# A change to a kernel

A Trainium2 kernel in raw Bass. Each change is traced through the code before it is run; then its result is given, and at the end why.

## The inputs

From the reference program:

~~~python
D_MODEL = 1024
BATCH = 1
SEQ = 512
DEPTH = 2
GRID_W = 64
CTX_LEN = 256
EPS = 1e-6
N_MOD = 6
F32 = jnp.float32
SSD_HEADS = 8
SSD_HEAD_DIM = 64
SSD_INNER = SSD_HEADS * SSD_HEAD_DIM
SSD_GROUPS = 2
SSD_STATE = 64
SSD_CONV_W = 3
SSD_CHUNK = 128
SSD_CONV_DIM = SSD_INNER + 2 * SSD_GROUPS * SSD_STATE
DIFF_HEADS = 4
DIFF_QK_DIM = 32
DIFF_V_DIM = 2 * DIFF_QK_DIM
DIFF_INNER = DIFF_HEADS * DIFF_V_DIM
MLA_HEADS = 4
MLA_Q_LORA = 192
MLA_KV_LORA = 128
MLA_NOPE = 64
MLA_ROPE = 32
MLA_V = 64
MLA_INNER = MLA_HEADS * MLA_V
MIX_WIDTH = SSD_INNER + DIFF_INNER + MLA_INNER
SSD_COLS = 2 * SSD_INNER + 2 * SSD_GROUPS * SSD_STATE + 2 * SSD_HEADS
DIFF_COLS = 3 * DIFF_HEADS * DIFF_V_DIM
MLA_COLS = MLA_Q_LORA + MLA_KV_LORA + MLA_ROPE
IN_COLS = SSD_COLS + DIFF_COLS + MLA_COLS
N_EXPERTS = 16
EC_CAPACITY = 2
EXPERT_FF = 1024
ROPE_BASE = 10000.0
Q_BLOCK = 128
kernel_name = 'hybrid_ssd_diffattn_mla_ecmoe_dit'
~~~

The reference program's inputs, by name, type and shape:

~~~text
x: float32 [1, 512, 1024]
c: float32 [1, 1024]
ctx: float32 [1, 256, 1024]
c_ctx: float32 [1024]
ada_w: float32 [2, 1024, 6144]
ada_b: float32 [2, 6144]
norm_mix_pre: float32 [2, 1024]
norm_mix_post: float32 [2, 1024]
norm_ffn_pre: float32 [2, 1024]
norm_ffn_post: float32 [2, 1024]
w_in: float32 [2, 1024, 2416]
ssd_conv_w: float32 [2, 3, 768]
ssd_conv_b: float32 [2, 768]
ssd_a_log: float32 [2, 2, 8]
ssd_dt_bias: float32 [2, 2, 8]
ssd_d: float32 [2, 8]
ssd_norm: float32 [2, 512]
diff_lam_q1: float32 [2, 32]
diff_lam_k1: float32 [2, 32]
diff_lam_q2: float32 [2, 32]
diff_lam_k2: float32 [2, 32]
diff_subln: float32 [2, 64]
mla_q_norm: float32 [2, 192]
mla_w_q_up: float32 [2, 192, 384]
mla_kv_norm: float32 [2, 128]
mla_w_kv_up: float32 [2, 128, 512]
w_out: float32 [2, 1024, 1024]
router_w: float32 [2, 1024, 16]
router_b: float32 [2, 16]
w_gate: float32 [2, 16, 1024, 1024]
w_up: float32 [2, 16, 1024, 1024]
w_down: float32 [2, 16, 1024, 1024]
~~~

## The kernel

This version passes the check below. Parts that the changes do not touch are left out, as marked.

~~~python
import itertools
import math
from contextlib import ExitStack
import numpy as np
import concourse.bass as bass
from concourse import mybir
ALU = mybir.AluOpType
ACT = mybir.ActivationFunctionType
F32 = mybir.dt.float32
U32 = mybir.dt.uint32
AX_X = mybir.AxisListType.X
P = 128
D = 1024
KD = D // P
DEPTH = 2
CTX, SEQ, GRID_W = 256, 512, 64
TOK = CTX + SEQ
# ... lines 18 to 22 left out
SI = SH * SP
CONV_T = (SI + 2 * SG * SN) // P
DH, DQ, DV = 4, 32, 64
MH, MQL, MKL, MN, MR, MV = 4, 192, 128, 64, 32, 64
MQK = MN + MR
# ... lines 28 to 42 left out
XRING = [RING + EXTRA] * (DEPTH - 1) + [len(LAST_HOMES)]
# ... lines 44 to 58 left out
def constants():
# ... lines 60 to 66 left out
    inv = np.float32(10000.0) ** (-np.arange(q, dtype=np.float32) / np.float32(q))
    pos = np.arange(SEQ)
    for p in range(P):
        d = p % DQ
        where = (pos // GRID_W if d < DQ // 2 else pos % GRID_W).astype(np.float32)
        ang = where * inv[d % q]
# ... lines 73 to 109 left out
def n_keys(t):
    return (CT if t < CT else NT) * P
# ... lines 112 to 115 left out
def job_plan():
    at, n = {}, 0
    for l in range(DEPTH):
        q = len(query_tiles(l))
        first = [("hc", 2), ("kc", 1), ("vc", 1), ("lc", 1), ("hl", 4)] if l else [("par", 1), ("ada0", 4), ("h", NT)]
        for name, c in [*first,
                        ("qk", 4), ("rot", 4), ("v", 1 if l else 2), ("datt", 4 * DH * q + (1 if l else 2)),
                        ("pre", 6), ("mq", 3), ("mrot", 2), ("mk", 2), ("mv", 2),
                        ("matt", 5 * MH // 2 * q + 1),
# ... lines 125 to 131 left out
    return at
def last_gate_job(l, s):
    return JOBS[l, "gf"] + 2 * s
def first_latents(l):
    return JOBS[l, "lc"] if l else JOBS[l, "datt"] + diff_jobs(DH * len(query_tiles(l)))["latents", 0, 0]
def diff_jobs(n):
    order = [("score", 0, 0), ("score", 0, 1), ("block", 0, 0)] + [("latents", 0, 0)] * (n == DH * NT)
# ... lines 139 to 146 stand in the diff
    share = {6: ((0, 4, 3, 1, 0, 0), (2, 3, 2, 1, 0, 0), (2, 3, 2, 1, 0, 0), (2, 2, 1, 1, 1, 1)),
             4: ((0, 3, 3, 2), (2, 2, 2, 2), (2, 2, 2, 2), (2, 2, 2, 2))}[n // DH][h]
    return (2 + h, sum(share[:i]), sum(share[:i + 1])) if share[i] else None
def latent_pair_steps(i, n):
    return [(6, (n - 1) // 2 + 2)[i] + k for k in range(4)] if i < 2 else [n] * 4
def pair_jobs(n):
    order = [("score", 0), ("block", 0), ("score", 1)]
    for u in range(2 * n):
        order += [("score", u + 2)] * (u + 2 < 2 * n) + [("turn", u)]
        order += [("value", u // 2 - 1)] * (u >= 2 and u % 2 == 0)
    order.append(("value", n - 1))
    return {job: i for i, job in enumerate(order)}
def ada_job(l, part, b):
    if part == 1:
        if b == 0:
            return JOBS[l, "datt"] + diff_jobs(DH * len(query_tiles(l)))["block", 0, 0]
        return JOBS[l, "pre"] + (1, 3, 5)[b - 1]
    if part == 2:
        if b == 0:
            return JOBS[l, "matt"] + pair_jobs(MH // 2 * len(query_tiles(l)))["block", 0]
# ... lines 167 to 180 left out
def tail_job(base, n, kind, i):
    order, early = [("mix", 0)], n == NT
    for c in range(n):
        order += [("mix", c + 1)] * (c + 1 < n) + [("ctx", 0), ("ctx", 1)] * (early and c == 4) + [("out", c)]
        order += [("turn", c - 1)] * (c >= 1) + [("ctx", 2)] * (early and c == 4)
    order.append(("turn", n - 1))
    return base + order.index((kind, i))
# ... lines 188 to 203 left out
def finished_gates(l, i):
    return [z for turn in Z_TURNS[l].get(i, ()) for z, part in turn if part == Z_PARTS - 1]
def norm_columns(tiles):
    return SG * tiles[0], len(tiles), SG * (tiles[-1] - tiles[0]) if len(tiles) > 1 else SG
def completed(c, q):
    step = {t: [q.index(t)] for t in q}
    for _, n, t in chunks():
        if t in q:
            step[t].append(n)
# ... lines 213 to 215 left out
def expert_blocks(l):
# ... lines 217 to 223 left out
    order, let_go = [], []
# ... lines 225 to 240 left out
class Slots:
    def __init__(self, ps, s_full, s_free, first):
        self.ps, self.s_full, self.s_free, self.first = ps, s_full, s_free, first
    def tile(self, j):
        return self.ps[j % NSLOT]
    def fill(self, j):
        return self.s_full[j % NSLOT], 1
    def free(self, j):
        return self.s_free[j % NSLOT], 1
    def filled(self, j, turn=0):
        return self.s_full[j % NSLOT], turn + (j // NSLOT + 1)
    def freed(self, j, turn=0):
        return self.s_free[j % NSLOT], turn + (j // NSLOT + 1)
    def empty(self, j, turn=0):
        return (self.s_free[j % NSLOT], turn + j // NSLOT) if j >= NSLOT else self.first
# ... lines 256 to 264 left out
def build(nc, T, out):
    JOB = JOBS
    with ExitStack() as ctx:
# ... lines 268 to 272 left out
        X = sb("resid", NT * D)
# ... lines 274 to 290 left out
        nmax, esum, rcol = sb("nmax", 8), sb("esum", 8), sb("rcol", 16)
        acol = sb("acol", 16)
        lam = sb("lam", 136)
# ... lines 294 to 302 left out
        J = Slots(ps, [sem(f"ps_full{i}") for i in range(NSLOT)], [sem(f"ps_free{i}") for i in range(NSLOT)],
                  (s_load, 16 * N_FIRST))
# ... lines 305 to 307 left out
        S = {n: sem(n) for n in [
            "aff_ctx", "gates_ctx", "rows_ctx", "choice_turned", "gate_used", "sums_full",
            "silu_ready", "mod_rows", "xn_ready", "h_by_dve", "h_by_act", "lam_dots", "lam_exps", "qk_roped", "late_keys0", "late_keys1", "mla_filled", "mla_copied",
            "negmax", "prob_ready", "o_ss", "o_rstd", "lat_ss", "lat_rstd", "lat_scaled", "kr_ready", "kr_all",
            "q_roped", "conv_mid", "xbc_ready", "dt_exp", "dt_w", "dt_ln", "neg_a", "la_ready",
            "dt_neg", "turned_cums", "spread_cums", "decayed",
# ... lines 314 to 329 left out
        def Xt(t):
            return X[:, t * D:(t + 1) * D]
        def ar(at, n):
            assert at + n <= arena_cols, (at, n)
            return A[:, at:at + n]
        def view(ap, **kw):
            (k, n), = kw.items()
            return ap.rearrange(f"p ({k} n) -> p {k} n", **{k: n})
        def spread(ap, n, axis, shape):
            return ap.unsqueeze(axis).to_broadcast(shape)
        hT = view(ar(0, KD * TOK), k=KD)
        a0 = KD * TOK
        matt = view(ar(a0, NT * 256), t=NT)
        mlaT = view(ar(a0 + NT * 256, 2 * TOK), k=2)
        a1 = a0 + NT * 512
        xn = [ar(a1 + i * D, D) for i in range(2)]
        junk = ar(a1 + 2 * D, D)
        QK = view(ar(a1, 4 * TOK), m=4)
        V = view(ar(a1 + 4 * TOK, NT * 256), t=NT)
# ... lines 349 to 355 stand in the diff
        QT, KT = view(ar(a1, MH * TOK), h=MH), view(ar(a1 + MH * TOK, MH * TOK), h=MH)
        VM = view(ar(a1 + 2 * MH * TOK, NT * 256), t=NT)
        a3 = a1 + 2 * MH * TOK + NT * 256
        MT = [view(ar(21952, 2 * MLA_COLS), t=2)]
        MT += [view(X[:, DH * TOK + 2 * i * MLA_COLS:DH * TOK + 2 * (i + 1) * MLA_COLS], t=2) for i in range(1, NT // 2)]
        msq = view(ar(a1, NT * (MQL + MKL)), t=NT)
        cq0, cq1, ckv = (ar(a3 + NT * MLA_COLS + i * TOK, TOK) for i in range(3))
# ... lines 363 to 365 left out
        QR = ar(a3 + NT * MLA_COLS + 3 * TOK, TOK)
        def xr(at, n):
            assert at + n <= NT * D, (at, n)
            return X[:, at:at + n]
        XC = 640 + SG
        XB = view(xr(0, CONV_T * TOK), m=CONV_T)
        XT = view(ar(a1, NT * XC), t=NT)
        ZS = ar(a1 + NT * XC, NT * SI)
        Y = view(ar(a1 + NT * (XC + SI), NT * SI), t=NT)
        a5 = a1 + NT * (XC + 2 * SI)
# ... lines 376 to 390 left out
        mixT = [view(ar(a1 + i * D, D), k=KD) for i in range(2)]
        GB = [ar(a1 + (2 + i) * D, D) for i in range(2)]
        diag = [view(ar(i * D, D), k=KD) for i in range(2)]
        rn, rn2 = ar(a1 + 10 * D, D), ar(a1 + 11 * D, D)
# ... lines 395 to 443 left out
        def expert_block(l, n):
            b, turn = n % XRING[l], n // XRING[l] + 1
# ... lines 446 to 581 left out
        def _(pool):
# ... lines 583 to 615 left out
            for l in range(DEPTH):
                phase()
                if l == 0:
# ... lines 619 to 622 left out
                    for l1 in range(DEPTH):
                        for t in query_tiles(l1):
                            pool.dma_start(sum_hbm[l1][t * P:(t + 1) * P, :].rearrange("p (a n) -> p a n", n=256),
                                           zero.unsqueeze(1).to_broadcast([P, 4, 256])).then_inc(s_fzero, 16)
# ... lines 627 to 644 left out
                for i in range(NT):
# ... lines 646 to 649 left out
                    for n in (2 * i, 2 * i + 1):
# ... lines 651 to 656 left out
                        pool.tensor_tensor(view(XW[n % 2], h=SH), view(XT[:, t, 0:SI], h=SH),
                                           w.unsqueeze(2).to_broadcast([P, SH, SP]), ALU.mult).then_inc(S["xw_ready"], 1)
# ... lines 659 to 712 left out
        def _(act):
# ... lines 714 to 727 left out
            def copy_out(dst, src, j, func=ACT.Copy, scale=1.0):
                act.wait_ge(*J.filled(j))
                act.activation(dst, src, func, scale=scale).then_inc(*J.free(j))
# ... lines 731 to 743 left out
            def rows_out(l, part):
# ... lines 745 to 748 left out
                else:
                    act.wait_ge(*J.filled(j))
                    act.activation(dst, J.tile(j)[:, 0:BLK], ACT.Copy).then_inc(*J.free(j))
            def columns_out(l, part):
                j = ada_job(l, part, 3)
                act.wait_ge(*J.filled(j))
                act.activation(mraw[:, 32 * part:32 * part + 32].rearrange("p (b c s) -> p b c s", b=4, s=2),
                               J.tile(j)[:, BLK:BLK + 32].rearrange("p (c b s) -> p b c s", c=4, s=2), ACT.Copy)\
                    .then_inc(*J.free(j))
# ... lines 758 to 772 left out
            def context_latents_out(l):
# ... lines 774 to 777 left out
                act.activation(MT[0][:, :, lc:MLA_COLS], two[:, :, lc:MLA_COLS], ACT.Copy).then_inc(*J.free(j))
# ... lines 779 to 801 left out
            for l in range(DEPTH):
# ... lines 803 to 811 left out
                act.activation(lam[:, 132:134], lam[:, 128:130], ACT.Exp).then_inc(S["lam_exps"], 1)
                tq = q[0] * P
                for m in range(4):
# ... lines 815 to 819 left out
                    ins.then_inc(*J.free(j))
                for i, (t0, n) in enumerate(((CT, NT - CT),) if l else ((0, 4), (4, 2))):
                    copy_out(V[:, t0:t0 + n, :].rearrange("p t n -> p (t n)"), J.tile(jb("v") + i)[:, 0:256 * n], jb("v") + i)
                if l:
                    act.wait_ge(s_xst, 16 * nq)
                nu = DH * nq
                dorder = diff_jobs(nu)
                def unit(kind, u, m=0):
                    return jb("datt") + dorder[kind, u, m]
                def map_exps(u):
                    nk = n_keys(q[u % nq])
                    if u >= 2:
                        act.wait_ge(*J.filled(unit("turn", u - 2)))
                    for m in range(2):
                        j, c = unit("score", u, m), 2 * (u % 2) + m
                        act.wait_ge(*a.next(S["negmax"]))
                        act.activation(PD[u % 2][m][:, 0:nk], J.tile(j)[:, 0:nk], ACT.Exp,
                                       bias=nmax[:, c:c + 1], accum_out=esum[:, c:c + 1]).then_inc(*J.free(j))
                def latents_out(t):
                    home = J.tile(unit("value", 0))[:, 512:1024]
# ... lines 840 to 845 stand in the diff
                    context_latents_out(l)
                map_exps(1)
                for u in range(nu):
# ... lines 849 to 863 stand in the diff
                    j = latent_job(l, i)
                    act.wait_ge(*J.filled(j))
                    v4 = J.tile(j)[:, :].rearrange("p (b q n) -> p b q n", b=2, q=4)
                    for s, (dst, r0, r1, col) in enumerate(((cq0, 0, P, R_QN), (cq1, 0, MQL - P, R_QN + 1),
                                                            (ckv, 0, P, R_KVN), (KT[:, 0, :], MN, MQK, None))):
                        if s < 2 and latent_start(l, i):
                            continue
# ... lines 871 to 873 left out
                    ins.then_inc(*J.free(j))
                def heads_out(dst, j, p, c0, scale):
# ... lines 876 to 879 left out
                    ins.then_inc(*J.free(j))
# ... lines 881 to 883 left out
                rsqrt(rstd[:, 4 * q[0]:4 * NT], ssum[:, 4 * q[0]:4 * NT], DV, S["o_rstd"])
# ... lines 885 to 889 left out
                copy_out(QR[:, CTX:TOK], J.tile(jb("mq"))[:, CTX:TOK], jb("mq"), scale=MQK ** -0.5)
# ... lines 891 to 895 left out
                for i, (t0, n) in enumerate(((0, 4), (4, 2))):
                    copy_out(VM[:, t0:t0 + n, :].rearrange("p t n -> p (t n)"), J.tile(jb("mv") + i)[:, 0:256 * n],
                             jb("mv") + i)
                np_ = MH // 2 * nq
                order = pair_jobs(np_)
                def pair(kind, i):
                    return jb("matt") + order[kind, i]
                def turned_probs(u):
                    nk = n_keys(q[u // 2 % nq])
                    if u >= 4:
                        act.wait_ge(*J.filled(pair("value", u // 2 - 2)))
                    copy_out(PT_m[u % 4][:, 0:nk], J.tile(pair("turn", u))[:, 0:nk], pair("turn", u))
                def exponentials(u):
                    nk, j, c = n_keys(q[u // 2 % nq]), pair("score", u), u % 3
                    if u >= 3:
                        act.wait_ge(*J.filled(pair("turn", u - 3)))
                    act.wait_ge(*a.next(S["negmax"]))
                    act.activation(PM[c][:, 0:nk], J.tile(j)[:, 0:nk], ACT.Exp, bias=nmax[:, c:c + 1],
                                   accum_out=esum[:, c:c + 1]).then_inc(*J.free(j))
# ... lines 915 to 951 left out
                act.activation(CR, J.tile(jb("acT"))[:, 0:TOK], ACT.Identity, bias=K[:, K_SEG + 4:K_SEG + 5],
                               scale=K[:, K_SEG + 5:K_SEG + 6]).then_inc(*J.free(jb("acT")))
                act.wait_ge(*J.filled(jb("acT") + 1))
                act.activation(CL, J.tile(jb("acT") + 1)[:, 0:TOK], ACT.Identity, bias=K[:, K_SEG + 5:K_SEG + 6],
                               scale=K[:, K_SEG + 6:K_SEG + 7]).then_inc(*J.free(jb("acT") + 1))
# ... lines 957 to 959 left out
                copy_out(ZS[:, 0:SI], J.tile(jb("z0"))[:, 0:SI], jb("z0"))
                for t in range(NT):
                    n = XC if t in q else 640
                    copy_out(XT[:, t, 0:n], J.tile(jb("xT") + t)[:, 0:n], jb("xT") + t)
# ... lines 964 to 1015 left out
                for s in range(streams(l)):
                    copy_out(GB[s], J.tile(jb("gm") + s)[:, :], jb("gm") + s)
                act.wait_ge(*J.filled(jb("rb")))
                act.activation(rbias[0:NE, :], J.tile(jb("rb"))[0:NE, 0:2], ACT.Copy).then_inc(*J.free(jb("rb")))
# ... lines 1020 to 1031 left out
                def logits_out(i):
                    act.wait_ge(S["routed"], stored(l) - nq + i + 1)
                    act.activation(lgT[:, q[i] * P:(q[i] + 1) * P], J.tile(tail("turn", i))[:, 0:P], ACT.Copy)\
                        .then_inc(*J.free(tail("turn", i)))
                copy_out(rrow, J.tile(jb("rb") + 1)[:, 0:2 * NE], jb("rb") + 1)
# ... lines 1037 to 1092 left out
                if not ctx_on:
# ... lines 1094 to 1096 left out
                    ins.then_inc(*J.free(jb("gf")))
# ... lines 1098 to 1100 left out
                if ctx_on:
                    copy_out(GBf[l][1], J.tile(last_gate_job(l, 1))[:, :], last_gate_job(l, 1))
# ... lines 1103 to 1116 left out
                def context_turned_out():
# ... lines 1118 to 1122 left out
                    ins.then_inc(*J.free(j))
                def latents_turned_out(b):
# ... lines 1125 to 1128 left out
                    ins.then_inc(*J.free(j))
                if ctx_on:
# ... lines 1131 to 1136 left out
                    copy_out(GBf[l][0], J.tile(last_gate_job(l, 0))[:, :], last_gate_job(l, 0))
# ... lines 1138 to 1147 left out
                    ins.then_inc(*J.free(j))
# ... lines 1149 to 1155 left out
        def _(dve):
# ... lines 1157 to 1165 left out
            def parameters(l):
                j, pc = JOB[l, "par"], par_l[l]
                dve.wait_ge(*J.filled(j))
                dve.tensor_copy(pc, J.tile(j)[:, 0:P]).then_inc(*J.free(j))
# ... lines 1170 to 1173 left out
            def rows_added(l, part, b):
                j, dst = ada_job(l, part, b), mrow[(3 * l + part) % 2][:, :]
                dve.wait_ge(*J.freed(rows_job(l, part, b - 1)))
                if b < 3:
                    dve.wait_ge(*J.filled(j))
                    TT(dst, J.tile(j)[:, 0:BLK], dst, ALU.add).then_inc(*J.free(j))
# ... lines 1180 to 1199 left out
            for l in range(DEPTH):
# ... lines 1201 to 1205 left out
                if l == 0:
                    parameters(0)
                    rows_added(0, 0, 1)
                    for t in range(NT):
# ... lines 1210 to 1212 left out
                        dve.tensor_copy(hT[:, :, t * P:(t + 1) * P], view(J.tile(turn_job(t))[:, :], k=KD))\
                            .then_inc(*J.free(turn_job(t)))
# ... lines 1215 to 1225 left out
                for i in range(2):
                    c = B_LAM + 64 * i
                    ins = TT(lam[:, 32 * i:32 * i + 32], rw[:, c:c + 32], rw[:, c + 32:c + 64], ALU.mult)
                ins.then_inc(dve_step, 1)
                dve.wait_ge(*v.next(dve_step))
                dve.tensor_reduce(lam[:, 128:130], view(lam[:, 0:64], a=2), AX_X, ALU.add).then_inc(S["lam_dots"], 1)
                dve.wait_ge(*v.next(S["lam_exps"]))
                TT(lam[:, 134:135], lam[:, 133:134], lam[:, 132:133], ALU.subtract).then_inc(dve_step, 1)
                dve.wait_ge(*v.next(dve_step))
                dve.tensor_scalar(lam[:, 135:136], lam[:, 134:135], -LINIT[l], None, ALU.add).then_inc(dve_step, 1)
                dve.wait_ge(*v.next(dve_step))
                for m in range(4):
# ... lines 1238 to 1242 left out
                    TT(rope_t[1], J.tile(j)[:, 0:SEQ], kc(K_SIN, SEQ), ALU.mult).then_inc(*J.free(j))
# ... lines 1244 to 1252 left out
                nu = DH * nq
                dorder = diff_jobs(nu)
                def unit(kind, u, m=0):
                    return jb("datt") + dorder[kind, u, m]
                def map_maxima(u):
                    nk = n_keys(q[u % nq])
                    for m in range(2):
                        j, c = unit("score", u, m), 2 * (u % 2) + m
                        dve.wait_ge(*J.filled(j))
                        if nk > 512:
                            dve.wait_ge(*v.next(S[f"late_keys{m}"]))
                        if u >= 2:
                            dve.wait_ge(*J.freed(unit("score", u - 2, m)))
# ... lines 1266 to 1289 stand in the diff
                        dve.wait_ge(*J.freed(first_latents(l)))
                    else:
                        dve.wait_ge(*v.next(S["mla_copied"], 2))
                    lc = latent_start(l, i)
                    TT(s2[:, :, lc:MQL + MKL], m2[:, :, lc:MQL + MKL], m2[:, :, lc:MQL + MKL], ALU.mult).then_inc(dve_step, 1)
                    dve.wait_ge(*v.next(dve_step))
                def latents_summed(i):
# ... lines 1297 to 1301 left out
                def latents_scaled(i):
                    m2, two = MT[i], slice(2 * i, 2 * i + 2)
                    dve.wait_ge(*v.next(S["lat_rstd"]))
                    if not latent_start(l, i):
                        TT(m2[:, :, 0:MQL], m2[:, :, 0:MQL], rstd[:, two].unsqueeze(2).to_broadcast([P, 2, MQL]), ALU.mult)
                    TT(m2[:, :, MQL:MQL + MKL], m2[:, :, MQL:MQL + MKL],
                       rstd[:, 8 + 2 * i:10 + 2 * i].unsqueeze(2).to_broadcast([P, 2, MKL]), ALU.mult)\
                        .then_inc(S["lat_scaled"], 1)
                map_maxima(0)
                diff_weigh(0)
                map_maxima(1)
                for u in range(nu + 1):
                    if u + 2 < nu:
# ... lines 1315 to 1330 stand in the diff
                                  AX_X, ALU.add).then_inc(S["o_ss"], 1)
                rows_added(l, 1, 1)
                dve.wait_ge(*v.next(S["o_rstd"]))
                for t in q:
                    o = matt[:, t, 0:256].rearrange("p (h n) -> p h n", h=DH)
                    TT(o, o, rstd[:, 4 * t:4 * t + 4].unsqueeze(2).to_broadcast([P, DH, DV]), ALU.mult)
                rows_added(l, 1, 2)
# ... lines 1338 to 1345 left out
                TT(lat, J.tile(j)[R, 0:SEQ], K[R, K_SIN:K_SIN + SEQ], ALU.mult).then_inc(*J.free(j))
# ... lines 1347 to 1354 left out
                TT(QR[:, CTX:TOK], J.tile(j)[:, 0:SEQ], kc(K_SIN, SEQ), ALU.mult).then_inc(*J.free(j))
# ... lines 1356 to 1361 left out
                order = pair_jobs(np_)
                def pair(kind, i):
                    return jb("matt") + order[kind, i]
                def probabilities(u):
                    nk, c = n_keys(q[u // 2 % nq]), u % 3
                    dve.wait_ge(*J.freed(pair("score", u)))
                    dve.reciprocal(rcol[:, c:c + 1], esum[:, c:c + 1]).then_inc(dve_step, 1)
                    dve.wait_ge(*v.next(dve_step))
                    dve.tensor_scalar(PM[c][:, 0:nk], PM[c][:, 0:nk], rcol[:, c:c + 1], None, ALU.mult)\
                        .then_inc(S["prob_ready"], 1)
                def maximum(u):
                    nk, c, j = n_keys(q[u // 2 % nq]), u % 3, pair("score", u)
# ... lines 1374 to 1376 left out
                    dve.tensor_reduce(nmax[:, c:c + 1], J.tile(j)[:, 0:nk], AX_X, ALU.max, negate=True)\
                        .then_inc(S["negmax"], 1)
                def pair_out(i):
                    j, t = pair("value", i), q[i % nq]
                    dve.wait_ge(*J.filled(j))
                    dve.tensor_copy(mlaT[:, i // nq, t * P:(t + 1) * P], J.tile(j)[:, 0:P]).then_inc(*J.free(j))
                maximum(0)
                maximum(1)
                for u in range(2 * np_ + 3):
# ... lines 1386 to 1389 left out
                    if u >= 3 and u % 2:
                        pair_out(u // 2 - 1)
# ... lines 1392 to 1394 left out
                TT(view(dts[0], t=NT), view(DTV, t=NT),
                   rw[:, B_DTB:B_DTB + 16].unsqueeze(1).to_broadcast([P, NT, 16]), ALU.add).then_inc(dve_step, 1)
# ... lines 1397 to 1424 left out
                for m in range(CONV_T):
# ... lines 1426 to 1437 left out
                    ins.then_inc(*J.free(j))
# ... lines 1439 to 1449 left out
                dve.tensor_copy(TOT, J.tile(j)[:, 96:192]).then_inc(*J.free(j))
# ... lines 1451 to 1458 left out
                TT(dq.rearrange("p t (g h) -> p t g h", g=SG), dtq.rearrange("p t (g h) -> p t g h", g=SG),
                   XT[:, t0:NT, 640:XC].unsqueeze(3).to_broadcast([P, nq, SG, HPG]), ALU.mult).then_inc(dve_step, 1)
                dve.wait_ge(*v.next(dve_step))
                TT(dq, dq, rw[:, B_DSK:B_DSK + SH].unsqueeze(1).to_broadcast([P, nq, SH]), ALU.add).then_inc(dve_step, 1)
# ... lines 1463 to 1488 left out
                def diagonal(s):
                    TT(diag[s], ident.unsqueeze(1).to_broadcast([P, KD, P]),
                       cGm[:, :, s].unsqueeze(2).to_broadcast([P, KD, P]), ALU.mult).then_inc(S["diag_ready"], 1)
# ... lines 1492 to 1495 left out
                def recur(n):
# ... lines 1497 to 1514 left out
                    if c:
                        et, hv = ET[:, (2 * t + d) * HPG:(2 * t + d + 1) * HPG], view(HS[d], h=HPG)
                        TT(hv, hv, et.unsqueeze(2).to_broadcast([P, HPG, SP]), ALU.mult).then_inc(dve_step, 1)
# ... lines 1518 to 1561 left out
                def normed_out(i):
                    dve.wait_ge(*J.filled(tail("turn", i)))
                    if i >= 2:
                        dve.wait_ge(S["routed"], stored(l) - nq + i - 1)
                    dve.tensor_copy(fT[i % 2], J.tile(tail("turn", i))[:, :]).then_inc(S["ft_ready"], 1)
                def mixed_out(i):
# ... lines 1568 to 1571 left out
                    TT(mixT[i % 2][:, 0:6, :], view(J.tile(j)[:, 0:6 * P], k=6),
                       fac[:, 0:6].unsqueeze(2).to_broadcast([P, 6, P]), ALU.mult).then_inc(*J.free(j))
                n0, px = l * NE, expert_banks(l)
                def modulated_rows(x, dst, src, n, parts, s, turned, done):
                    dve.wait_ge(S[turned], n0 + x + 1)
                    x4 = dst.rearrange("p (c h n) -> p c h n", h=parts, n=n)
                    TT(x4, src.rearrange("p (c h n) -> p c h n", h=parts, n=n),
                       cF[:, :, s].rearrange("p (h c) -> p c h", h=parts).unsqueeze(3)
                       .to_broadcast([P, KD // parts, parts, n]), ALU.mult).then_inc(dve_step, 1)
                    dve.wait_ge(*v.next(dve_step))
                    TT(x4, x4, mod3[:, 24:32, s].rearrange("p (h c) -> p c h", h=parts).unsqueeze(3)
                       .to_broadcast([P, KD // parts, parts, n]), ALU.add).then_inc(S[done], 1)
# ... lines 1584 to 1593 left out
                def affinities(g, n, done):
                    e4 = ex[:, 0:6 * NE].rearrange("p (a g n) -> p a g n", a=2, g=3)[:, :, g:g + n, :]
                    top, tot, inv = (ssum[:, c:c + 6].rearrange("p (a g) -> p a g", a=2)[:, :, g:g + n] for c in (32, 40, 48))
                    dve.tensor_reduce(top, e4, AX_X, ALU.max).then_inc(dve_step, 1)
                    dve.wait_ge(*v.next(dve_step))
                    TT(e4, e4, top.unsqueeze(3).to_broadcast([P, 2, n, NE]), ALU.subtract).then_inc(S["shifted"], 1)
# ... lines 1600 to 1602 left out
                    dve.reciprocal(inv, tot).then_inc(dve_step, 1)
                    dve.wait_ge(*v.next(dve_step))
                    TT(e4, e4, inv.unsqueeze(3).to_broadcast([P, 2, n, NE]), ALU.mult).then_inc(S[done], 1)
# ... lines 1606 to 1615 left out
                def context_affinities():
# ... lines 1617 to 1621 left out
                    ins.then_inc(*J.free(j))
                    dve.wait_ge(*J.freed(j))
                    affinities(2, 1, "aff_ctx")
                def context_choice():
                    j, lanes = tail("ctx", 1), slice(0, NE)
                    dve.wait_ge(*J.filled(j))
                    dve.tensor_copy(aT_c[0][lanes, :], J.tile(j)[lanes, 0:256]).then_inc(*J.free(j))
# ... lines 1629 to 1635 left out
                def context_rows():
# ... lines 1637 to 1639 left out
                    dve.tensor_copy(row_gate[:, NE:2 * NE], J.tile(j)[:, 64:64 + NE]).then_inc(*J.free(j))
# ... lines 1641 to 1648 left out
                for i, t in enumerate(q):
# ... lines 1650 to 1653 left out
                    dve.scalar_tensor_tensor(rn2, J.tile(j)[:, :], rstd[:, t:t + 1], GB[1 if t < CT else 0],
                                             ALU.mult, ALU.mult).then_inc(*J.free(j))
# ... lines 1656 to 1690 left out
                ins.then_inc(*J.free(jb("lg")))
# ... lines 1692 to 1725 left out
                for e in range(NE):
                    if ctx_on and e == NE - 1:
                        for s in (1, 0):
                            TT(diagf[s], ident.unsqueeze(1).to_broadcast([P, KD, P]),
                               cGf[:, :, s].unsqueeze(2).to_broadcast([P, KD, P]), ALU.mult).then_inc(S["diag_ready"], 1)
                    if ctx_on and e:
                        hidden_ctx(e)
                    if not ctx_on and e == NE - 1:
# ... lines 1734 to 1737 left out
                        TT(last_diag, ident.unsqueeze(1).to_broadcast([P, KD, P]),
                           cGf[:, :, 0].unsqueeze(2).to_broadcast([P, KD, P]), ALU.mult).then_inc(S["diag_ready"], 1)
# ... lines 1740 to 1758 left out
                def context_turned_out():
# ... lines 1760 to 1763 left out
                    ins.then_inc(*J.free(j))
                def latents_turned_out(b):
# ... lines 1766 to 1769 left out
                    ins.then_inc(*J.free(j))
# ... lines 1771 to 1779 left out
                if ctx_on:
# ... lines 1781 to 1793 left out
                    dve.tensor_copy(V[:, 0:CT, :].rearrange("p t n -> p (t n)"), J.tile(j)[:, 0:256 * CT]).then_inc(*J.free(j))
# ... lines 1795 to 1800 left out
        def _(pe):
# ... lines 1802 to 1807 left out
            def arrived(j, turn=0):
                pe.wait_ge(ring_full[j % RING], turn + (j // RING + 1) * 16)
                return ringv(j)
            def feature_major(j, w, col, n, t0=0, ready=None):
                pe.wait_ge(*J.empty(j))
# ... lines 1813 to 1820 left out
            def token_major(j, w, tiles, n, stride, at=0):
                pe.wait_ge(*J.empty(j))
# ... lines 1823 to 1828 left out
            def turn_tile(j, src, n=KD):
                pe.wait_ge(*J.empty(j))
                o = J.tile(j)
                for k in range(n):
                    ins = pe.transpose(o[:, k * P:(k + 1) * P], src(k), ident)
                ins.then_inc(*J.fill(j))
            def block_rows(l, part, b, first=None):
                j, n = ada_job(l, part, b), block_base(l) + ada_load(part, b)
                alone = not (l and part == 0)
                if not first:
                    if alone or b == 0:
                        pe.wait_ge(*J.empty(j))
# ... lines 1841 to 1862 left out
            def gate_rows(j, dg):
                pe.wait_ge(*w_.next(S["diag_ready"]))
                pe.wait_ge(*J.empty(j))
# ... lines 1866 to 1870 left out
            def parameters_turned(l):
                j = JOB[l, "par"]
                pe.wait_ge(*J.empty(j))
# ... lines 1874 to 1889 left out
            def context_rows_of_layer(j):
                for t in range(CT):
                    next_rows_ready(t)
                    for k in range(KD):
                        b = k // 4
                        if t == 0 and k % 4 == 0:
                            pe.wait_ge(*J.empty(j + b))
# ... lines 1897 to 1900 left out
            def latent_rows_of_layer(j):
                for b in range(4):
                    pe.wait_ge(*J.empty(j + b))
# ... lines 1904 to 1911 left out
            def context_of_layer(l, wb):
                context_rows_of_layer(JOB[l, "hc"])
                w, j = arrived(wb + 4), JOB[l, "kc"]
                pe.wait_ge(*J.empty(j))
# ... lines 1916 to 1927 left out
            for l in range(DEPTH):
# ... lines 1929 to 1944 left out
                for m in range(4):
                    j = jb("rot") + m
                    pe.wait_ge(*J.freed(jb("qk") + m))
                    pe.wait_ge(*J.empty(j))
# ... lines 1949 to 1961 left out
                nu = DH * nq
                dorder = diff_jobs(nu)
                def unit(kind, u, m=0):
                    return jb("datt") + dorder[kind, u, m]
                def map_scores(u):
                    h, t = u // nq, q[u % nq]
                    for m in range(2):
                        pe.wait_ge(*J.empty(unit("score", u, m)))
                    for n, (c0, c1) in enumerate(spans(t)):
                        for m in range(2):
                            j, r = unit("score", u, m), slice(64 * n + 32 * m, 64 * n + 32 * m + 32)
                            ins = mm(J.tile(j)[:, c0:c1], QH[h][r, t * P:(t + 1) * P], KH[h][r, c0:c1], start=True, stop=True)
                            if n:
# ... lines 1975 to 1988 stand in the diff
                        pe.wait_ge(*w_.next(S["mla_copied"]))
                    home = J.tile(unit("value", 0))[:, 512:1024]
                    for k in range(k0, k1):
                        ins = mm(home[:, 0:MLA_COLS + 16], hT[:, k, t * P:(t + 1) * P], w[:, k, 0:MLA_COLS + 16],
                                 start=k == 0, stop=k == KD - 1)
                    if k1 == KD:
                        ins.then_inc(S["mla_filled"], 1)
                map_scores(0)
                block_rows(l, 1, 0)
                w = arrived(wb + 6)
                if l == 0:
                    pe.wait_ge(s_dtw, 16)
                    token_major(unit("latents", 0), w[:, :, 0:MLA_COLS + 16], range(CT), MLA_COLS + 16, 512)
                map_scores(1)
                for u in range(nu):
                    if u + 2 < nu:
# ... lines 2005 to 2015 stand in the diff
                    j, (c0, m) = latent_job(l, i), ((0, P), (P, MQL - P), (MQL, P), (MLA_COLS - MQK, MQK))[s]
                    if n == 0:
                        pe.wait_ge(*w_.next(S["lat_scaled"]))
                        pe.wait_ge(*J.empty(j))
                    if s < 2 and latent_start(l, i):
                        return
# ... lines 2022 to 2040 left out
                def queries(j, c, columns_of=None):
                    pe.wait_ge(*J.empty(j))
# ... lines 2043 to 2054 left out
                pe.wait_ge(*J.empty(j))
# ... lines 2056 to 2059 left out
                pe.wait_ge(*J.empty(j))
                mm(J.tile(j)[:, 0:SEQ], kc(K_ROT), QR[:, CTX:TOK], start=True, stop=True).then_inc(*J.fill(j))
                for p in range(2):
                    j = jb("mk") + p
                    pe.wait_ge(*J.empty(j))
# ... lines 2065 to 2068 left out
                for i, tiles in enumerate((range(0, 4), range(4, 6))):
                    j = jb("mv") + i
                    pe.wait_ge(*J.empty(j))
# ... lines 2072 to 2085 left out
                order = pair_jobs(np_)
                def pair(kind, i):
                    return jb("matt") + order[kind, i]
                def pair_scores(u):
                    h, t, j = 2 * (u // 2 // nq) + u % 2, q[u // 2 % nq], pair("score", u)
                    pe.wait_ge(*J.empty(j))
# ... lines 2092 to 2095 left out
                def pair_values(i):
                    n, j = n_keys(q[i % nq]) // P, pair("value", i)
                    for u in (2 * i, 2 * i + 1):
                        pe.wait_ge(*J.freed(pair("turn", u)))
                    pe.wait_ge(*J.empty(j))
                    for k in range(n):
                        for b in range(2):
                            h = 2 * (i // nq) + b
                            ins = mm(J.tile(j)[64 * b:64 * b + 64, 0:P], VM[:, k, h * MV:(h + 1) * MV],
                                     PT_m[(2 * i + b) % 4][:, k * P:(k + 1) * P], start=k == 0, stop=k == n - 1)
                    ins.then_inc(*J.fill(j))
# ... lines 2107 to 2113 left out
                    turn_tile(pair("turn", u), lambda k: PM[u % 3][:, k * P:(k + 1) * P], n_keys(q[u // 2 % nq]) // P)
# ... lines 2115 to 2129 left out
                pe.wait_ge(*J.empty(j))
# ... lines 2131 to 2136 left out
                for at, j in ((8 - HPG, jb("acT")), (8, jb("acT") + 1)):
                    if at == 8:
                        pe.wait_ge(*w_.next(S["log_ready"]))
                    pe.wait_ge(*J.empty(j))
# ... lines 2141 to 2153 left out
                pe.wait_ge(*J.empty(j))
# ... lines 2155 to 2165 left out
                for t in range(NT):
                    pe.wait_ge(*J.empty(jb("xT") + t))
# ... lines 2168 to 2270 left out
                pe.wait_ge(*J.empty(j))
# ... lines 2272 to 2283 left out
                    turn_tile(tail("turn", i), lambda k: Xt(q[i])[:, k * P:(k + 1) * P])
# ... lines 2285 to 2291 left out
                        ins = mm(J.tile(tail("turn", i))[r:r + 32, 0:P], wrs[s][:, k * 32:(k + 1) * 32],
                                 fT[i % 2][:, k * P:(k + 1) * P], start=k < 4, stop=k >= 4)
# ... lines 2294 to 2300 left out
                def logits(i, o, c):
                    t = q[i]
                    pe.wait_ge(*J.freed(tail("turn", i)))
                    return mm(o[:, c:c + NE], lgT[:, t * P:(t + 1) * P], K[:, K_SEL:K_SEL + NE],
                              start=True, stop=True)
                def context_logits():
                    j = tail("ctx", 0)
                    pe.wait_ge(*J.empty(j))
# ... lines 2309 to 2311 left out
                def context_affinities_turned():
                    j = tail("ctx", 1)
                    pe.wait_ge(*w_.next(S["aff_ctx"]))
                    pe.wait_ge(*J.empty(j))
# ... lines 2316 to 2319 left out
                def context_slots_turned():
                    j, lanes = tail("ctx", 2), slice(0, NE)
                    pe.wait_ge(*w_.next(S["gates_ctx"]))
                    pe.wait_ge(*J.empty(j))
# ... lines 2324 to 2328 left out
                pe.wait_ge(*J.empty(j))
# ... lines 2330 to 2332 left out
                for i in range(nq):
# ... lines 2334 to 2337 left out
                    pe.wait_ge(*J.empty(j))
# ... lines 2339 to 2348 left out
                pe.wait_ge(*J.empty(j))
# ... lines 2350 to 2368 left out
                def block(n):
                    pieces, full, value = expert_block(l, n)
                    pe.wait_ge(full, value)
# ... lines 2372 to 2515 left out
                if ctx_on:
                    context_hidden_turned(0)
                    pe.wait_ge(S["hidT_ctx"], n0 + 1)
                    pe.wait_ge(*J.freed(tail("turn", nq - 2)))
# ... lines 2520 to 2595 left out
~~~

## The check

Each version is built for the chip and then run in the instruction-level simulator with its race detector on. The run must end, and the outputs must be finite and agree with the reference within bounds. A version can fail by a data race, a semaphore race, a deadlock, NaN or inf, wrong values, a read of memory that it has not written, or a refusal by the build. The simulator fills memory that was never written with NaN and refuses most reads of bytes that still belong to an earlier tile. The race detector takes semaphore waits and drains, with what follows from them, as order. Queue order serves between TensorE's matmuls and transposes, except in the row-tile case below; on another engine it does not order a compute instruction's write after an earlier compute instruction's read, whatever the distance. It also counts as data races, when nothing orders them, two engines on one PSUM bank and 32-partition quadrant, reads included; two matmuls from different row tiles of one tiling mode into one bank and quadrant; and two Pool instructions in which different Q7 cores both read or both write the same 16 partitions, the cores being counted from each operand's start partition. A wait on an engine's compute instruction covers its earlier compute instructions. Most reads of SBUF or PSUM bytes last written under another tensor's name are refused, padding included.

## Change 1, to the kernel above

~~~diff
--- before.py
+++ after.py
@@ -139,8 +139,8 @@
     order += [("score", 1, 0), ("score", 1, 1)]
     for u in range(n):
         order += [("score", u + 2, m) for m in range(2)] * (u + 2 < n) + [("turn", u, 0)]
-        order += [("value", u - 1, 0)] * (u >= 1)
-    order.append(("value", n - 1, 0))
+        order += [("value" if u % 2 else "back", (u - 1) // 2, 0)] * (u >= 1)
+    order.append(("back", n // 2 - 1, 0))
     return {job: i for i, job in enumerate(order)}
 def latent_products(u, n):
     h, i = divmod(u, n // DH)
@@ -349,7 +349,8 @@
         a2 = a1 + 4 * TOK + NT * 256
         rope_t = [ar(a2 + i * SEQ, SEQ) for i in range(2)]
         PD = [[ar(a2 + (2 * i + m) * TOK, TOK) for m in range(2)] for i in range(2)]
-        PT_d = [ar(a2 + (4 + i) * TOK, TOK) for i in range(2)]
+        PT_d = [ar(a2 + (4 + i) * TOK, TOK) for i in range(2)] + [ar(a1 + 4 * TOK - 1024, TOK), X[:, 5184:5184 + TOK]]
+        OT = [X[:, DH * TOK + i * P:DH * TOK + (i + 1) * P] for i in range(2)]
         KH = [ar(a2 + (6 + h) * TOK, TOK) for h in range(DH)]
         QH = [X[:, h * TOK:(h + 1) * TOK] for h in range(DH)]
         osq = ar(a1, NT * 256)
@@ -840,6 +841,10 @@
                     act.wait_ge(*a.next(S["mla_filled"]))
                     act.activation(view(DTV, t=NT)[:, t, :], home[:, MLA_COLS:MLA_COLS + 16], ACT.Copy)
                     act.activation(MT[t // 2][:, t % 2, :], home[:, 0:MLA_COLS], ACT.Copy).then_inc(S["mla_copied"], 1)
+                def pair_out(i):
+                    if i >= 2:
+                        act.wait_ge(*J.filled(unit("back", i - 2)))
+                    copy_out(OT[i % 2], J.tile(unit("value", i))[:, 0:P], unit("value", i))
                 map_exps(0)
                 rows_out(l, 1)
                 if l == 0:
@@ -849,15 +854,18 @@
                     if u + 2 < nu:
                         map_exps(u + 2)
                     nk = n_keys(q[u % nq])
-                    if u >= 2:
-                        act.wait_ge(*J.filled(unit("value", u - 2)))
-                    copy_out(PT_d[u % 2][:, 0:nk], J.tile(unit("turn", u))[:, 0:nk], unit("turn", u))
+                    if u >= 4:
+                        act.wait_ge(*J.filled(unit("value", u // 2 - 2)))
+                    copy_out(PT_d[u % 4][:, 0:nk], J.tile(unit("turn", u))[:, 0:nk], unit("turn", u))
+                    if u >= 2 and u % 2 == 0:
+                        pair_out(u // 2 - 1)
                     lp = latent_products(u, nu)
                     if lp is not None and lp[2] == KD:
                         latents_out(lp[0])
                     for i in range(2):
                         if u == latent_pair_steps(i, nu)[2]:
                             latent_norms(i)
+                pair_out(nu // 2 - 1)
                 latent_norms(2)
                 phase()
                 def turned_latents(i):
@@ -1266,24 +1274,26 @@
                         dve.tensor_reduce(nmax[:, c:c + 1], J.tile(j)[:, 0:nk], AX_X, ALU.max,
                                           negate=True).then_inc(S["negmax"], 1)
                 def diff_weigh(u):
-                    nk, c, r = n_keys(q[u % nq]), 2 * (u % 2), 2 * (u % 4)
+                    nk, c, r = n_keys(q[u % nq]), 2 * (u % 2), 2 * (u % 8)
                     for m in range(2):
                         dve.wait_ge(*J.freed(unit("score", u, m)))
-                    if u >= 4:
-                        dve.wait_ge(*J.freed(unit("value", u - 4)))
+                    if u >= 8:
+                        dve.wait_ge(*J.freed(unit("back", u // 2 - 4)))
                     dve.reciprocal(rcol[:, r:r + 2], esum[:, c:c + 2]).then_inc(dve_step, 1)
                     dve.wait_ge(*v.next(dve_step))
-                    dve.scalar_tensor_tensor(rcol[:, 8 + r:9 + r], esum[:, c:c + 1], lam[:, 135:136],
+                    dve.scalar_tensor_tensor(rcol[:, r + 1:r + 2], esum[:, c:c + 1], lam[:, 135:136],
                                              rcol[:, r + 1:r + 2], ALU.mult, ALU.mult).then_inc(dve_step, 1)
                     dve.wait_ge(*v.next(dve_step))
                     p1, p2 = PD[u % 2]
-                    dve.scalar_tensor_tensor(p1[:, 0:nk], p2[:, 0:nk], rcol[:, 8 + r:9 + r], p1[:, 0:nk],
+                    dve.scalar_tensor_tensor(p1[:, 0:nk], p2[:, 0:nk], rcol[:, r + 1:r + 2], p1[:, 0:nk],
                                              ALU.mult, ALU.add).then_inc(S["prob_ready"], 1)
-                def diff_finish(u):
-                    h, t, j = u // nq, q[u % nq], unit("value", u)
+                def pair_finish(i):
+                    u, j = 2 * i, unit("back", i)
+                    h, t = u // nq, q[u % nq]
                     dve.wait_ge(*J.filled(j))
-                    dve.tensor_scalar(matt[:, t, h * DV:(h + 1) * DV], J.tile(j)[:, 0:DV],
-                                      rcol[:, 2 * (u % 4):2 * (u % 4) + 1], None, ALU.mult).then_inc(*J.free(j))
+                    inv = view(rcol[:, 0:16], u=8)[:, u % 8:u % 8 + 2, 0:1]
+                    TT(matt[:, t:t + 2, h * DV:(h + 1) * DV], view(J.tile(j)[:, 0:P], b=2), inv.to_broadcast([P, 2, DV]),
+                       ALU.mult).then_inc(*J.free(j))
                 def latents_squared(i):
                     m2, s2 = MT[i], msq[:, 2 * i:2 * i + 2, :]
                     if i == 0:
@@ -1315,16 +1325,16 @@
                         map_maxima(u + 2)
                     if u + 1 < nu:
                         diff_weigh(u + 1)
-                    if u >= 1 and u < nu:
-                        diff_finish(u - 1)
+                    if u >= 3 and u % 2:
+                        pair_finish((u - 3) // 2)
                     for i in range(3):
                         for k, step in ((0, latents_squared), (1, latents_summed), (3, latents_scaled)):
                             if u == latent_pair_steps(i, nu)[k]:
                                 step(i)
                                 if u == nu and k == 1:
-                                    diff_finish(nu - 1)
+                                    pair_finish(nu // 2 - 1)
                 phase()
-                dve.wait_ge(*J.freed(unit("value", nu - 1)))
+                dve.wait_ge(*J.freed(unit("back", nu // 2 - 1)))
                 TT(view(osq[:, 0:nq * 256], t=nq), matt[:, t0:NT, 0:256], matt[:, t0:NT, 0:256], ALU.mult).then_inc(dve_step, 1)
                 dve.wait_ge(*v.next(dve_step))
                 dve.tensor_reduce(ssum[:, 4 * t0:4 * NT], osq[:, 0:nq * 256].rearrange("p (a n) -> p a n", n=DV),
@@ -1975,14 +1985,18 @@
                                 ins.then_inc(S[f"late_keys{m}"], 1)
                             else:
                                 ins.then_inc(*J.fill(j))
-                def diff_values(u):
-                    h, j, n = u // nq, unit("value", u), n_keys(q[u % nq]) // P
-                    pe.wait_ge(*J.freed(unit("turn", u)))
+                def pair_values(i):
+                    h, j, n = 2 * i // nq, unit("value", i), n_keys(q[2 * i % nq]) // P
+                    for u in (2 * i, 2 * i + 1):
+                        pe.wait_ge(*J.freed(unit("turn", u)))
                     pe.wait_ge(*J.empty(j))
                     for k in range(n):
-                        ins = mm(J.tile(j)[:, 0:DV], PT_d[u % 2][:, k * P:(k + 1) * P], V[:, k, h * DV:(h + 1) * DV],
-                                 start=k == 0, stop=k == n - 1)
+                        for b in range(2):
+                            ins = mm(J.tile(j)[DV * b:DV * b + DV, 0:P], V[:, k, h * DV:(h + 1) * DV],
+                                     PT_d[(2 * i + b) % 4][:, k * P:(k + 1) * P], start=k == 0, stop=k == n - 1)
                     ins.then_inc(*J.fill(j))
+                def pair_turned_back(i):
+                    turn_tile(unit("back", i), lambda k: OT[i % 2], 1)
                 def latent_part(u):
                     t, k0, k1 = latent_products(u, nu)
                     if t > 2 and k0 == 0:
@@ -2005,11 +2019,16 @@
                         map_scores(u + 2)
                     pe.wait_ge(*w_.next(S["prob_ready"]))
                     turn_tile(unit("turn", u), lambda k: PD[u % 2][0][:, k * P:(k + 1) * P], n_keys(q[u % nq]) // P)
-                    if u >= 1:
-                        diff_values(u - 1)
+                    if u == 1:
+                        pe.wait_ge(*J.empty(unit("value", 0)))
+                    if u >= 2 and u % 2 == 0:
+                        pair_values(u // 2 - 1)
+                    if u >= 3 and u % 2:
+                        pair_turned_back((u - 3) // 2)
                     if latent_products(u, nu) is not None:
                         latent_part(u)
-                diff_values(nu - 1)
+                pair_values(nu // 2 - 1)
+                pair_turned_back(nu // 2 - 1)
                 pe.wait_ge(*w_.next(S["mla_copied"]))
                 def turned_latent(i, n):
                     b, s = divmod(n, 4)
~~~

### Trace

1. Hunks in order.
 - `diff_jobs`: value jobs now go one per pair, plus a "back" job per pair.
 - Layout: two more PT_d buffers and two OT buffers.
 - ACT: adds `pair_out`, and PT_d is indexed by `u % 4`.
 - DVE: rcol is indexed by `u % 8`; `pair_finish` replaces `diff_finish`; the trailing wait now names "back".
 - PE: `pair_values`, `pair_turned_back`, and a wait at u == 1.

2. Job counts. At u≥1 one entry is added per u: u=1 value 0, u=2 back 0, u=3 value 1, ..., u=23 value 11, then back 11. That is 24 entries, as before, so `4 * DH * q` still holds. For nu=16 the last is back 7. All keys used by the printed lines exist.

3. Slots. Tiles are 1024 fp32 wide (4 KiB), so PSUM's 16 KiB per partition allows at most four. NSLOT itself is left out; four fits. Numbers for layer 0, relative to the base: scores 0 at 0,1; block 2; latents 3; scores 1 at 4,5; scores 2 at 6,7; turn 0 at 8; scores 3 at 9,10; turn 1 at 11; value 0 at 12; scores 4 at 13,14; turn 2 at 15; back 0 at 16; turn 3 at 19; value 1 at 20. Modulo 4, values and backs share a slot with turn 0, later turns have their own, and scores hold the other two. Layer 1 (turn 0 at 7, value 0 at 11, back 0 at 15) has the same relation.

4. Does late issue break slot order? PE issues value 0 after turn 2 (12 after 15) and back 0 after turn 3 (16 after 19). The inversions are between different slots; the shared slot still sees 12, 16, 20. Its frees alternate ACT, DVE, each before the next fill's `J.empty`, so no wait can be met by a foreign increment.

5. Deadlock, first trips.
 - PE u=2: `map_scores(4)` needs scores 3 freed by ACT in its u=1. Turn 2 needs turn 1 freed. `pair_values(0)` needs turns 0 and 1 freed.
 - ACT u=2: `map_exps(4)` needs turn 2 filled and negmax 4 (DVE u=2); then turn 2 is copied; then `pair_out(0)` waits on value 0, which PE issues without needing more from ACT.
 - PE u=3: scores 5, turn 3 (prob_ready 3 from DVE u=2), back 0 after value 0 is freed.
 - DVE u=3: `map_maxima(5)`, `diff_weigh(4)`, then `pair_finish(0)`.
 - PE u=4: value 1 needs back 0 freed, which DVE's u=3 gives.
 No cycle.

6. Middle trip with the latent work, u=8. ACT's `pair_out(3)` needs value 3, which needs back 2 freed at DVE u=7. `latent_norms(0)` follows and uses sums DVE made at u=7. DVE's `latents_scaled(0)` at u=9 waits on that. PE u=8 needs prob_ready 8, made at DVE u=7. Progress continues.

7. Last trips, nu=24. PE u=23 issues back 10; after the loop, value 11 and back 11. Value 11 needs back 10 freed, done by DVE u=23. ACT issues `pair_out(10)` at u=22 and `pair_out(11)` after the loop, then `latent_norms(2)`. DVE at u=24 squares, sums, `pair_finish(11)`, scales. Squaring needs the u=23 latents, which PE issues before value 11. It ends. For nu=16 the finish is index 6 at u=15, then 7.

8. Does removing `diff_values(0)` at u=1 expose `home`? Columns 512:1024 of that slot may hold turn 0 (768 wide in layer 1). The new `pe.wait_ge(*J.empty(unit("value", 0)))` stands before `latent_part(1)` and means turn 0 is freed. Values and backs use columns 0:128, the other bank, so ACT or DVE reading there while PE fills `home` does not share a bank.

9. Matmul operands. `V[:, k, 64 columns]` is lhsT, PT_d the 128-column rhs; output is 64 partitions at 0 or 64. The Trainium skill's PSUM page clears has_written per bank and written quadrants, so the two interleaved groups, in quadrants 0-1 and 2-3, keep separate bits. Contraction is over all 128 rows, so these are column tiles, not row tiles. Both members of a pair have the same n_keys and head, since nq is 6 or 4 and the tiles pair as (0,1), (2,3), (4,5).

10. Values. OT holds (b, d) by token; transposing gives token by (b, d), and `view(..., b=2)` matches `matt[:, t:t+2, ...]`. `inv` takes columns 2(u%8) and 2(u%8)+2; u%8 is at most 6, so the slice ends at 8. diff_weigh puts the λ factor in r+1, leaving 1/esum1 in r. The arithmetic is unchanged. One PSUM input and one SBUF input are legal on VectorE.

11. rcol reuse. `diff_weigh(8)` writes columns 0:2 after `freed(back 0)`, and u=9 waits on the same. The reader runs at DVE u=3, so the wait is met. In-place r+1 follows a dve_step wait. Before later phases, `freed(unit("back", nu // 2 - 1))` covers the final reads.

12. PT_d and OT hazards. PT_d[0] is rewritten at u=4 after value 0 is filled; u=6 waits value 1. OT[0] is rewritten at i=2 after back 0 is filled. PE reads OT after `J.empty(back)`, which is the increment of the ACT copy itself.

13. Addresses. a1 = 6144+3072 = 9216. PT_d[2] is 11264..12032: above msq's end (11136) and osq's (10752), below V (12288). It lies over QK m=2,3 and junk. Could a KH or QH copy still be reading QK? `map_scores` prints no per-head wait, so all heads' copies must precede score 0, and ACT writes only after turn 2. QT later covers it, behind jobs that follow PE's last value.

14. In X, MLA_COLS=352: MT[1] is 3776..4480 and MT[2] 4480..5184. OT is 3072..3328, after QH's end 3072; PT_d[3] is 5184..5952, under 6144. In layer 1 ACT waits `s_xst` first. Layer 0's readers of X tile 5 precede hT, hence V, which ACT waited on. Most other users of X above 5184 are in left-out lines.

15. Weighing: no fault found. The riskiest accesses are the unguarded first writes of PT_d[2] and PT_d[3]. They are closed by ACT's wait for the filled turn, itself behind all scores' inputs, and by `s_xst`. The forecast is a pass, with a residue for unseen users of X.

Verdict before the run: it passes the check (chance of passing: 83 in 100).

### Result

The version failed with a data race.

~~~text
RaceCondition: Single-core race (core 0)
WRITE(resid) without proper synchronization with prior op READ(resid) which is PE instruction #559, but this WRITE is only synchronized with PE instructions through #551.
Prior Instruction I-6481 :  PE Matmult wait:S[ps_free3]>=28 out=[dt.float32@ps3_set:[[1024, 128], [1, 128]]] in=[dt.float32@const_set:[[1705, 128], [1, 128]], dt.float32@resid_set+3072:[[6144, 128], [1, 128]]] start_tensor_calc=True stop_tensor_calc=True is_transpose=True tile_size=(128, 128) tile_position=(0, 0)  update:S[ps_full3]++1
Current Instruction I-1606 : ACT Activation wait:S[ps_full1]>=29 out=[dt.float32@resid_set+3072:[[6144, 128], [1, 128]]] in=[dt.float32@ps1_set:[[1024, 128], [1, 128]], 0, 1, 0] func=ActivationFunctionType.Copy  update:S[ps_free1]++1
~~~

## Trying a fix

ACT's `pair_out` write of `OT[0]` (`resid_set+3072`) waits for `ps_full1` at 29, which is job 113; PE's transpose reading it waits for `ps_free3` at 28, which is job 115. Layer 0's `datt` base is 21, so these are value 10 (21+92) and back 10 (21+94). The transpose should follow that very copy. Until u=21 a value and its back are four jobs apart, so `J.empty` of the back waits for the copy. From u=22 no scores are added, the gap shrinks to two, and `turn_tile(unit("back", i), ...)` waits only for a score's release. Back 11 is one job behind value 11; layer 1's backs 6 and 7 slip alike. `pair_turned_back` must wait for the value's release itself, which mends all four whatever the slots.

~~~diff
--- before.py
+++ after.py
@@ -1997,4 +1997,5 @@
                     ins.then_inc(*J.fill(j))
                 def pair_turned_back(i):
+                    pe.wait_ge(*J.freed(unit("value", i)))
                     turn_tile(unit("back", i), lambda k: OT[i % 2], 1)
                 def latent_part(u):
~~~

`copy_out` in `pair_out` increments exactly the awaited semaphore, so each transpose follows its copy; where the slots agree, the wait repeats `J.empty`. It adds no cycle: value 10 is copied in ACT's u=22 before PE's back 10 at u=23, and value 11 is copied after ACT's loop, with nothing needed from back 11. No count or space changes. The remaining risk is layer 1, where left-out users of X above 5184 or of QK could race with the new buffers. Chance of passing: 88 in 100.

The patched version passed the check.

The pass confirms the diagnosis; the patched version was not run on a chip. The line cures the fault, and it gives up no part of the change and no legitimate overlap. One statement of the try is too wide: "waits only for a score's release" fits back 10 and, in layer 1, back 6, while backs 11 and 7 wait for the releases of turns 22 and 14.

## Why change 1 failed

The deciding rule is the slot arithmetic of `J.empty`: it names the previous job of the same slot, so it covers a copy only when that copy, a later compute instruction of ACT, or an instruction that already follows the copy through waits freed that previous job. The detector takes only waits and drains, and what follows from them, as order between ACT and PE. Before the change the value's result took no such handoff: DVE read the value's own PSUM tile behind `J.filled` of that same job. A chip would be harmed: the Trainium skill's architecture page says engines synchronize only through semaphores, so PE can transpose pair 8's stale data.

The trace in hindsight. Step 12 is wrong: "PE reads OT after `J.empty(back)`, which is the increment of the ACT copy itself." It rested on step 3's "values and backs share a slot", computed only for the first entries and carried to the end. Step 2 had counted 24 entries but not their positions. Printing the tail of `order` for n = 24 would have shown it: value 10 at 92, turn 22 at 93, back 10 at 94, turn 23 at 95, value 11 at 96, back 11 at 97.

Step 4's claim that the shared slot's frees alternate ACT, DVE likewise ends there. Step 7 is false where it says "Value 11 needs back 10 freed": entry 96 follows 92, so it needs value 10 freed. Step 15 named the first writes of PT_d as the riskiest access; the OT handoff was the weak one, and the patched version passed with those writes unchanged.

To carry over. When a cross-engine read is ordered only because producer and consumer jobs happen to share a rotating slot, compute the slot of every pair through the tail, where conditional jobs drop out. Otherwise look for a wait that covers the producer's own copy: one on that copy, on a later compute instruction of its engine, or on something that follows from such a wait.
